# A change to a kernel

A Trainium2 kernel in raw Bass. Each change is traced through the code before it is run; then its result is given, and at the end why.

## The inputs

From the reference program:

~~~python
D_MODEL = 2048
BATCH = 1
SEQ = 256
DEPTH = 1
D_MIX = D_MODEL
CONV_WIDTH = D_MIX // 4
CONV_GROUPS = 4
CONV_GROUP_DIM = CONV_WIDTH // CONV_GROUPS
CONV_K = 3
ATTN_HEAD_DIM = 64
ATTN_HEADS = (D_MIX // 4) // ATTN_HEAD_DIM
ATTN_KV_HEADS = 2
ATTN_WIDTH = ATTN_HEADS * ATTN_HEAD_DIM
ATTN_KV_WIDTH = ATTN_KV_HEADS * ATTN_HEAD_DIM
WINDOW = 128
ATTN_BLOCK = 128
GDN_HEAD_DIM = 128
GDN_WIDTH = D_MIX - CONV_WIDTH - ATTN_WIDTH
GDN_HEADS = GDN_WIDTH // GDN_HEAD_DIM
GDN_CONV_K = 4
GDN_CHUNK = 64
D_FF = 4 * D_MODEL
EPS = 1e-6
IN_SPLITS = (CONV_WIDTH, CONV_WIDTH, CONV_WIDTH,
             ATTN_WIDTH, ATTN_KV_WIDTH, ATTN_KV_WIDTH,
             GDN_WIDTH, GDN_WIDTH, GDN_WIDTH, GDN_WIDTH,
             GDN_HEADS, GDN_HEADS)
D_IN = sum(IN_SPLITS)
kernel_name = "hybrid_parallel_heads_conv_swa_gdn"
_drawn_inputs = setup_inputs
def setup_inputs(seed: int = 0) -> dict:
    key = jax.random.key(seed)
    ks = jax.random.split(key, 18)
    f32 = jnp.float32
    def nrm(k, shape, scale):
        return jax.random.normal(k, shape, f32) * scale
    def gain(k, shape):
        return 1.0 + 0.05 * jax.random.normal(k, shape, f32)
    dt = jnp.exp(jax.random.uniform(ks[12], (DEPTH, GDN_HEADS), f32, math.log(1e-3), math.log(1e-1)))
    return {
        "x": nrm(ks[0], (BATCH, SEQ, D_MODEL), 1.0),
        "norm1_g": gain(ks[1], (DEPTH, D_MODEL)),
        "w_in": nrm(ks[2], (DEPTH, D_MODEL, D_IN), D_MODEL ** -0.5),
        "conv_w": nrm(ks[3], (DEPTH, CONV_K, CONV_WIDTH), CONV_K ** -0.5),
        "conv_out_g": gain(ks[4], (DEPTH, CONV_WIDTH)),
        "q_norm_g": gain(ks[5], (DEPTH, ATTN_HEAD_DIM)),
        "k_norm_g": gain(ks[6], (DEPTH, ATTN_HEAD_DIM)),
        "attn_sinks": nrm(ks[7], (DEPTH, ATTN_HEADS), 1.0),
        "attn_out_g": gain(ks[8], (DEPTH, ATTN_WIDTH)),
        "gdn_conv_w": nrm(ks[9], (DEPTH, GDN_CONV_K, 3 * GDN_WIDTH), GDN_CONV_K ** -0.5),
        "gdn_A_log": jnp.log(jax.random.uniform(ks[10], (DEPTH, GDN_HEADS), f32, 1.0, 16.0)),
        "gdn_dt_bias": dt + jnp.log(-jnp.expm1(-dt)),
        "gdn_norm_g": gain(ks[11], (DEPTH, GDN_HEAD_DIM)),
        "w_out": nrm(ks[13], (DEPTH, D_MIX, D_MODEL), D_MIX ** -0.5),
        "norm2_g": gain(ks[14], (DEPTH, D_MODEL)),
        "w_up": nrm(ks[15], (DEPTH, D_MODEL, D_FF), D_MODEL ** -0.5),
        "w_down": nrm(ks[16], (DEPTH, D_FF, D_MODEL), D_FF ** -0.5),
    }
def setup_inputs(seed=0):
    import zlib
    import numpy as np
    out = dict(_drawn_inputs(seed))
    spreads = {}
    factors = {'conv_out_g': 2.78, 'attn_sinks': 64.0, 'attn_out_g': 2.87, 'gdn_norm_g': 2.981}
    for name, (base, spread) in spreads.items():
        noise = np.random.default_rng([zlib.crc32(name.encode()), seed]).standard_normal(out[name].shape)
        drawn = base * np.exp(spread * noise) if base else spread * noise
        out[name] = __import__('jax').numpy.asarray(drawn.astype(out[name].dtype))
    for name, factor in factors.items():
        out[name] = (out[name] * factor).astype(out[name].dtype)
    return out
~~~

## The kernel

This version passes the check below. Parts that the changes do not touch are left out, as marked.

~~~python
from contextlib import ExitStack
from math import log
import concourse.bass as bass
from concourse import mybir
F32 = mybir.dt.float32
F32R = mybir.dt.float32r
ALU = mybir.AluOpType
ACT = mybir.ActivationFunctionType
AX_X = mybir.AxisListType.X
P = 128
EPS = 1e-6
NEG = -1e30
# ... lines 13 to 15 left out
def build(nc, x, norm1_g, w_in, conv_w, conv_out_g, q_norm_g, k_norm_g, attn_sinks, attn_out_g,
          gdn_conv_w, gdn_A_log, gdn_dt_bias, gdn_norm_g, w_out, norm2_g, w_up, w_down, out):
    S, D = x.shape[1], x.shape[2]
    FF = w_up.shape[2]
    MT = S // P
    KT = D // P
    NB = 512
    CT = NB // P
    KPC = 2
    CPB = KT // KPC
# ... lines 26 to 30 left out
    KV = 2
    HG, DG = gdn_A_log.shape[1], gdn_norm_g.shape[1]
# ... lines 33 to 41 left out
    BLOCKS = [("kv", AT_K), ("aq", AT_Q),
# ... lines 43 to 55 left out
    C_LOOP = C_MLP + CPB
    PER = CPB + NCB * CPG
# ... lines 58 to 61 left out
    assert PER % RING == 0 and C_LOOP % RING == 0
    A_KV = CPB + 1
    A_Q = 2 * CPB
# ... lines 65 to 74 stand in the diff
        def sb(name, shape, dt=F32):
            return ctx.enter_context(nc.sbuf_tensor(name, shape, dt))
        def sem(name):
# ... lines 78 to 81 left out
        x_sb = sb("x_sb", [P, MT, D])
# ... lines 83 to 87 left out
        tok = sb("tok", [P, MT, NB])
        fm_a = sb("fm_a", [P, CT, S])
        fm_b = sb("fm_b", [P, CT, S])
        buf = [sb(f"buf{i}", [P, 2 * NB]) for i in range(4)]
        buf += [x_sb[:, i // 2, (i % 2) * 2 * NB:(i % 2 + 1) * 2 * NB] for i in range(4)]
        half = [sb(f"half{i}", [P, NB]) for i in range(6)]
        ident = sb("ident", [P, P])
        ones = sb("ones", [P, P])
        ones_r = sb("ones_r", [P, P], F32R)
        pair_ones_r = sb("pair_ones_r", [P, P], F32R)
        upper = sb("upper", [P, P])
# ... lines 99 to 105 stand in the diff
        rows_b = half[0][0:56, P:2 * P]
        rows_n = half[0][0:KT, 2 * P:3 * P]
        cols_a = sb("cols_a", [P, 96])
        cols_b = sb("cols_b", [P, 56])
        heads_bc = sb("heads_bc", [P, 3, HG])
        ss = sb("ss", [P, MT, NCB])
        ssum = sb("ssum", [P, MT])
        rstd = sb("rstd", [P, MT])
        ba = sb("ba", [P, MT, BA])
        sc = [sb(f"sc{i}", [P, HG, MT]) for i in range(12)]
# ... lines 116 to 124 left out
        side = ctx.enter_context(nc.psum_tensor("side", [P, 4, NB], F32))
# ... lines 126 to 134 left out
        const_step = sem("const_step")
# ... lines 136 to 147 left out
        att_pT, att_pT1, att_pT0, att_o, att_oe, att_on = (sem(n) for n in (
            "att_pT", "att_pT1", "att_pT0", "att_o", "att_oe", "att_on"))
        cm_a, cm_prod, cm_first, cm_step, cm_out, cm_sq, cm_sum, cm_ln, cm_rs, cm_on = (sem(n) for n in (
            "cm_a", "cm_prod", "cm_first", "cm_step", "cm_out", "cm_sq", "cm_sum", "cm_ln", "cm_rs", "cm_on"))
        z_silu, z_prod = sem("z_silu"), sem("z_prod")
        ones_ready = sem("ones_ready")
        att_full, att_lo, cm_sqhi, cm_sqlo = (sem(n) for n in ("att_full", "att_lo", "cm_sqhi", "cm_sqlo"))
# ... lines 155 to 166 stand in the diff
            "hid_relu", "hid_turned", "hid_sq", "hid_hi", "hid_lo"))
        x_dram = x.rearrange("o (m p) d -> (o p) m d", p=P)
        out_dram = out.rearrange("o (m p) d -> (o p) m d", p=P)
# ... lines 170 to 177 left out
        def side_ps(i):
            return side[:, 2 * i:2 * i + 2].rearrange("p m n -> p (m n)")
        def tiles(t, n):
            return t.rearrange("p (a b) -> p a b", a=n)
        def over(t, n):
            return t.unsqueeze(1).to_broadcast([P, n, t.shape[1]])
# ... lines 184 to 186 left out
        vals = tiles(buf[1][:, NB:NB + MT * KV * DA], MT)
        p1 = tiles(buf[2][:], 4)
        p0 = tiles(half[0][:], 4)
        def turn_ps(which, j):
            if which == 0:
                return (side_ps(0), pair_ps(1), side_ps(1), side_ps(0))[j]
# ... lines 193 to 198 stand in the diff
        def block_ps(b):
            return side_ps(0) if b == NBLK - 1 else pair_ps(b % 2)
        def tap(b, k, t):
            first = {"gq": 0, "gk": HG, "gv": 2 * HG}[BLOCKS[b][0]]
            return k * GC_TILES + first + CT * ((b - 2) // 3) + t
        def raw_value(c):
            return 16 * (c // RING + 1) + 16 * min(c // RING + 1, CPB // RING)
        block = ctx.enter_context(nc.Block())
        @block.sync
        def _(sp):
# ... lines 209 to 253 left out
                             x_sb[:, :, n * NB:(n + 1) * NB]).then_inc(out_stored, 16)
            for m in range(MT):
# ... lines 256 to 262 stand in the diff
            def step(ins):
                steps[0] += 1
                ins.then_inc(const_step, 1)
                pool.wait_ge(const_step, steps[0])
            def where(t, base, pattern, mult, fill, op=ALU.is_ge):
                step(pool.affine_select(out=t, in_=t, compare_op=op, fill=fill, base=base,
                                        pattern=pattern, channel_multiplier=mult))
            step(pool.memset(ident[:], 1.0))
            where(ident[:], 0, [[-1, P]], 1, 0.0, ALU.is_equal)
            step(pool.memset(eps_col[:], EPS))
# ... lines 273 to 281 left out
            for i, v in enumerate((gdn_A_log, gdn_dt_bias, attn_sinks)):
                pool.dma_start(heads_bc[:, i], v[0].partition_broadcast(P)).then_inc(heads_loaded, 16)
            step(pool.memset(q_scale[:], -0.5 * log(DG)))
            step(pool.memset(ones[:], 1.0))
            step(pool.memset(upper[:], 1.0))
            where(upper[:], 0, [[1, P]], -1, 0.0)
            step(pool.memset(upper_add[:], 0.0))
            where(upper_add[:], 0, [[1, P]], -1, NEG)
            step(pool.memset(pair_ones[:], 0.0))
            step(pool.memset(pair_ones[0:DA, 0:DA], 1.0))
            step(pool.memset(pair_ones[DA:P, DA:P], 1.0))
# ... lines 293 to 307 stand in the diff
                if b == 0:
                    pool.wait_ge(att_on, 1)
                    pool.wait_ge(att_scores, KV)
                else:
                    pool.wait_ge(gdn_Y, 6 * b)
# ... lines 313 to 315 left out
            pool.wait_ge(att_oe, KV)
            square_of(buf[5], flat(fm_b[:]), att_full)
            squares_of_keys_and_queries(0)
            for b in range(2):
                h = slice(4 * b, 4 * b + 4)
                units = 2 * CT
                pool.wait_ge(gate_dve, 13)
                if b == 0:
                    pool.wait_ge(att_scores, KV)
                    pool.wait_ge(att_o, KV)
                else:
                    pool.wait_ge(gdn_Y, 6 * b)
# ... lines 328 to 348 stand in the diff
                else:
                    squares_of_keys_and_queries(1)
# ... lines 351 to 354 left out
        def _(act):
            def hi(loaded, slot, n=NB, used=None):
# ... lines 357 to 359 left out
                act.activation(w_hi[:, slot, :, 0:n], raw[:, slot, :, 0:n], ACT.Copy).then_inc(hi_ready, 1)
# ... lines 361 to 363 left out
            def inverse_root(ps, tmp, scale, waited, value, ln_sem, out_sem, bias=0.0):
                act.wait_ge(waited, value)
                act.activation(tmp, ps, ACT.Ln, scale=scale, bias=eps_col[:, 0:1]).then_inc(ln_sem, 1)
                act.wait_ge(ln_sem, value)
                act.activation(tmp, tmp, ACT.Exp, scale=-0.5, bias=bias).then_inc(out_sem, 1)
# ... lines 369 to 392 left out
            def mixed(order, first, src, gain, waited, value):
                act.wait_ge(waited, value)
                if gain is None:
                    act.activation(mix_hi[:, first:first + CT], src[:], ACT.Copy).then_inc(mix_hi_ready, 1)
# ... lines 397 to 401 left out
            def copy_block(b):
                act.wait_ge(chunk_done, after(b))
# ... lines 404 to 417 left out
            def side_work(c):
# ... lines 419 to 450 left out
                for kv in range(KV):
# ... lines 452 to 461 left out
                    if c == a + 6:
                        act.wait_ge(att_pT, kv + 1)
                        act.activation(buf[3][:], side_ps(0), ACT.Copy).then_inc(att_pT1, 1)
                    if c == a + 7:
                        act.wait_ge(att_o, kv + 1)
                        act.activation(fm_b[:, 2 * kv:2 * kv + 2].rearrange("p r (m q) -> p m r q", m=MT),
                                       side[:, 3].rearrange("p (m r q) -> p m r q", m=MT, r=2),
                                       ACT.Copy).then_inc(att_oe, 1)
                if c == A_NORM:
                    act.wait_ge(att_oe, KV)
# ... lines 472 to 499 left out
                if c == after(AT_CC) + 1:
                    act.wait_ge(blk_turned, AT_CC + 1)
                    act.activation(flat(fm_a[:]), pair_ps(AT_CC % 2), ACT.Copy).then_inc(cm_a, 1)
# ... lines 503 to 517 left out
                if c == after(AT_CB) + 5:
                    mixed(1, 0, fm_b, CO, cm_on, 1)
                for i in range(2):
                    b = AT_Z + i
                    if c == after(b) + 1:
                        act.wait_ge(blk_turned, b + 1)
# ... lines 524 to 536 stand in the diff
            def gdn(i, s):
                k_t, q_t, v_t = qkv[i]
                if s == 1:
                    if i:
                        act.wait_ge(gdn_on, i)
                    inverse_root(side_ps(0), buf[2][:], 1.0, gdn_sum, 2 * i + 1, gdn_ln, gdn_rs)
                if s == 2:
                    inverse_root(side_ps(1), buf[3][:], 1.0, gdn_sum, 2 * i + 2, gdn_ln, gdn_rs, bias=q_scale[:, 0:1])
                if s == 3:
                    act.wait_ge(gdn_grow, i + 1)
                    act.activation(tiles(half[0][:], CT),
                                   side_ps(0).rearrange("p (h m t) -> p h m t", h=CT, m=MT)[:, :, 1],
                                   ACT.Exp).then_inc(gdn_eg, 1)
# ... lines 550 to 582 stand in the diff
            hi_of(0)
            act.wait_ge(cols_ready, 1)
            for j in range(2):
                piece(0, j)
                hi_of(j + 1)
            act.wait_ge(const_step, 3)
            for c in range(C_LOOP):
                if c < CPB or c >= C_OUT:
# ... lines 591 to 605 left out
            def square_hidden(value):
                act.wait_ge(hid_turned, value)
                act.activation(flat(fm_a[:]), side_ps(1), ACT.Square).then_inc(hid_sq, 1)
            def hidden_hi(value):
                act.wait_ge(hid_sq, value)
                act.activation(mix_hi[:, 0:CT], fm_a[:], ACT.Copy).then_inc(hid_hi, 1)
            relu(C_LOOP)
            square_hidden(1)
            def turn(it, last=False):
                for s in range(PER):
# ... lines 616 to 624 left out
                    if last and s == CPB + 5:
                        act.wait_ge(hid_sq, FB)
                        act.activation(mix_hi[:, CT:2 * CT], fm_a[:], ACT.Copy).then_inc(hid_hi, 1)
# ... lines 628 to 633 left out
        def _(dve):
            def lo(ready, slot, n=NB):
                dve.wait_ge(hi_ready, ready)
                dve.tensor_tensor(w_lo[:, slot, :, 0:n], raw[:, slot, :, 0:n],
                                  w_hi[:, slot, :, 0:n].bitcast(F32), ALU.subtract).then_inc(lo_ready, 1)
# ... lines 639 to 641 left out
            def square(which, n):
# ... lines 643 to 650 left out
                dve.tensor_tensor_reduce(fm_a[:, 2:4].rearrange("p a b -> p (a b)"), cols, cols, 1.0, 0.0,
                                         ALU.mult, ALU.add, ss[:, 1, n:n + 1]).then_inc(ss_dve, 1)
            def sum_of_squares(which):
                dve.wait_ge(ss_act, NCB * (which + 1))
                dve.wait_ge(ss_dve, NCB * (which + 1))
                dve.tensor_reduce(ssum[:], ss[:], AX_X, ALU.add).then_inc(ssum_ready, 1)
            def piece(which, j):
                ps = turn_ps(which, j)
                for t in range(CT):
                    k = CT * j + t
                    if t % KPC == 0:
                        dve.wait_ge(h_hi_ready, which * CPB + k // KPC + 1)
# ... lines 663 to 667 left out
            def mixed(order, first, src, gain):
                dve.wait_ge(mix_hi_ready, order + 1)
                if gain is None:
                    dve.tensor_tensor(mix_lo[:, first:first + CT], src[:],
                                      mix_hi[:, first:first + CT].bitcast(F32), ALU.subtract).then_inc(mix_lo_ready, 1)
# ... lines 673 to 677 left out
            def add_group(done, pair, n):
                dve.wait_ge(chunk_done, done)
                cols = x_sb[:, :, n * NB:(n + 1) * NB]
                dve.tensor_tensor(cols, main[:, pair], cols, ALU.add).then_inc(group_added, 1)
# ... lines 682 to 689 left out
            def side_work(c):
# ... lines 691 to 705 left out
                if c == A_KV + 2:
                    dve.wait_ge(att_rs, 1)
                    dve.scalar_tensor_tensor(att_k, pair_ps(0)[:, 0:NB], cols_b[:, KG:KG + 1], buf[4][:, 0:NB],
                                             ALU.mult, ALU.mult).then_inc(att_qk, 1)
# ... lines 710 to 739 left out
                if c == A_Q + 2:
                    dve.wait_ge(att_rs, 2)
                    dve.scalar_tensor_tensor(buf[0][:], pair_ps(1), cols_b[:, QG:QG + 1], buf[4],
                                             ALU.mult, ALU.mult).then_inc(att_qk, 1)
                    dve.wait_ge(att_qk, 2)
                    dve.engine_nop().then_inc(pair_free, 1)
                for kv in range(KV):
# ... lines 747 to 757 left out
                    if c == a + 2:
# ... lines 759 to 765 left out
                        dve.tensor_scalar(nmx[:], mxs[:], -1.0, None, ALU.mult).then_inc(att_nm, 1)
# ... lines 767 to 772 left out
                    if c == a + 4:
                        dve.wait_ge(att_exp, kv + 1)
                        dve.tensor_tensor(dsum[:], den[:], es[:], ALU.add).then_inc(att_den, 1)
# ... lines 776 to 779 left out
                        dve.tensor_tensor(p0, p0, along(rden[:, 4:8], P), ALU.mult).then_inc(att_p, 1)
                    if c == a + 6:
                        dve.wait_ge(att_pT, kv + 1)
                        dve.tensor_copy(half[1][:], side[:, 2]).then_inc(att_pT0, 1)
                if c == A_NORM + 1:
# ... lines 785 to 787 left out
                    dve.tensor_tensor(rest, buf[5], rounded.bitcast(F32), ALU.subtract).then_inc(att_lo, 1)
                if c == A_NORM + 2:
                    dve.wait_ge(att_rs, 3)
                    dve.tensor_tensor(flat(fm_b[:]), flat(fm_b[:]), buf[4], ALU.mult).then_inc(att_on, 1)
# ... lines 792 to 811 left out
                if c == after(AT_CX) + 1:
                    dve.wait_ge(blk_turned, AT_CX + 1)
                    dve.wait_ge(cm_a, 1)
                    dve.tensor_tensor(flat(fm_a[:]), pair_ps(AT_CX % 2), flat(fm_a[:]), ALU.mult).then_inc(cm_prod, 1)
# ... lines 816 to 831 left out
                if c == after(AT_CB) + 1:
                    dve.wait_ge(blk_turned, AT_CB + 1)
                    dve.wait_ge(cm_step, 2)
                    dve.tensor_tensor(flat(fm_b[:]), pair_ps(AT_CB % 2), flat(fm_b[:]), ALU.mult).then_inc(cm_out, 1)
                if c == after(AT_CB) + 2:
# ... lines 837 to 839 left out
                    dve.tensor_tensor(rest, flat(fm_a[:]), rounded.bitcast(F32), ALU.subtract).then_inc(cm_sqlo, 1)
                if c == after(AT_CB) + 4:
                    dve.wait_ge(cm_rs, 1)
                    dve.engine_nop().then_inc(pair_free, 1)
                    dve.tensor_tensor(flat(fm_b[:]), flat(fm_b[:]), flat(tok[:]), ALU.mult).then_inc(cm_on, 1)
                if c == after(AT_CB) + 5:
                    mixed(1, 0, fm_b, CO)
                for i in range(2):
                    b = AT_Z + i
                    if b == NBLK - 1 and c == after(b):
                        dve.wait_ge(blk_copied, NBLK)
                        dve.engine_nop().then_inc(pair_free, 1)
                    if c == after(b) + 2:
                        dve.wait_ge(z_silu, i + 1)
                        if b < NBLK - 1:
                            dve.engine_nop().then_inc(pair_free, 1)
                        dve.wait_ge(gdn_on, i + 1)
# ... lines 857 to 862 stand in the diff
                h = slice(4 * i, 4 * i + 4)
                if s == 0:
                    for n in range(2):
# ... lines 866 to 868 left out
                        dve.tensor_tensor(rest, (buf[4], buf[0][:])[n], rounded.bitcast(F32), ALU.subtract).then_inc(gdn_sqlo, 1)
                if s == 2:
                    dve.wait_ge(gdn_rs, 2 * i + 1)
                    dve.tensor_tensor(flat(k_t[:]), flat(k_t[:]), buf[2][:], ALU.mult).then_inc(gdn_kn, 1)
                if s == 3:
                    dve.wait_ge(gdn_rs, 2 * i + 2)
                    dve.tensor_tensor(flat(q_t[:]), flat(q_t[:]), buf[3][:], ALU.mult).then_inc(gdn_qn, 1)
                    dve.wait_ge(gdn_eg, i + 1)
                    if i == 0:
                        dve.wait_ge(att_scores, KV)
                    else:
                        dve.wait_ge(gdn_Y, 6 * i)
                    dve.tensor_tensor(tiles(buf[0][:], units), tiles(side_ps(0), units), over(upper_add[:], units),
                                      ALU.add).then_inc(gdn_rm, 1)
                if s == 4:
# ... lines 884 to 886 left out
                    dve.tensor_tensor(buf[3][:], side_ps(1), flat(k_t[:]), ALU.mult).then_inc(gdn_kb, 1)
                if s == 5:
                    dve.wait_ge(gdn_vT, i + 1)
                    dve.tensor_tensor(tiles(buf[6], units), tiles(side_ps(0), units), along(flat(beta[:, h]), P),
                                      ALU.mult).then_inc(gdn_vb, 1)
# ... lines 892 to 894 left out
                    dve.tensor_tensor(tiles(half[1][:], CT), kb, tiles(half[0][:], CT), ALU.mult).then_inc(gdn_kbe, 1)
                    dve.tensor_tensor(tiles(half[2][:], CT), q_t[:, :, P:S], tiles(half[0][:], CT),
                                      ALU.mult).then_inc(gdn_kbe, 1)
                if s == 6:
                    dve.wait_ge(gdn_gram, i + 1)
                    dve.wait_ge(gdn_dec, i + 1)
                    dve.tensor_tensor(buf[4], side_ps(1), buf[0][:], ALU.mult).then_inc(gdn_AT, 1)
                if s == 7:
                    dve.wait_ge(gdn_qk, i + 1)
                    dve.tensor_tensor(buf[5], side_ps(0), buf[0][:], ALU.mult).then_inc(gdn_QKT, 1)
                if s == 8:
                    dve.wait_ge(gdn_ktok, i + 1)
# ... lines 907 to 936 stand in the diff
            dve.wait_ge(cols_turned, 1)
            dve.tensor_copy(cols_b[:, N1:N1 + KT], main[:, 0, 0, 0:KT]).then_inc(cols_ready, 1)
# ... lines 939 to 942 left out
            for c in range(C_LOOP):
                if c < CPB or c >= C_OUT:
# ... lines 945 to 954 left out
            def hidden_lo(value):
                dve.wait_ge(hid_hi, value)
                dve.tensor_tensor(mix_lo[:, 0:CT], fm_a[:], mix_hi[:, 0:CT].bitcast(F32),
                                  ALU.subtract).then_inc(hid_lo, 1)
            def turn(it, last=False):
                for s in range(PER):
# ... lines 961 to 966 left out
                    if last and s == CPB + 6:
                        dve.wait_ge(hid_hi, FB)
                        dve.tensor_tensor(mix_lo[:, CT:2 * CT], fm_a[:], mix_hi[:, CT:2 * CT].bitcast(F32),
                                          ALU.subtract).then_inc(hid_lo, 1)
# ... lines 971 to 979 left out
            for m in range(MT):
                cols = x_sb[:, m, D - NB:D]
                dve.tensor_tensor(cols, main[:, (G_MLP + NCB) % 2, m], cols, ALU.add).then_inc(group_added, 1)
        @block.tensor
        def _(pe):
# ... lines 985 to 999 left out
            def turn_piece(which, j):
# ... lines 1001 to 1004 left out
                else:
# ... lines 1006 to 1008 left out
                    if j > 1:
                        pe.wait_ge(h_lo_ready, CPB + CPG * (j - (j == 2)))
# ... lines 1011 to 1045 left out
            def side_work(c):
# ... lines 1047 to 1054 left out
                if c == 6:
                    pe.wait_ge(h_lo_ready, 3 * CPG)
                    pe.wait_ge(rows_loaded, 16 * 9)
                    pe.transpose(side[:, 3, 0:NROWS_B], rows_b[0:NROWS_B, :],
                                 ident[0:NROWS_B, 0:NROWS_B]).then_inc(cols_turned, 1)
                    pe.wait_ge(convw_loaded, 16)
                    pe.transpose(side[:, 3, P:P + 96], rows_a, ident[0:96, 0:96]).then_inc(cols_turned, 1)
                if c == A_KV + 1:
                    pe.wait_ge(att_sq, 1)
                    pe.wait_ge(const_step, N_CONST)
# ... lines 1065 to 1070 left out
                if c == A_Q + 1:
                    pe.wait_ge(att_sq, 2)
                    pe.wait_ge(att_rs, 1)
                    sums(side_ps(0), pair_ones, buf[4]).then_inc(att_sum, 1)
                for kv in range(KV):
# ... lines 1076 to 1099 left out
                    if c == a + 6:
# ... lines 1101 to 1111 left out
                        ins.then_inc(att_o, 1)
                if c == A_NORM + 1:
                    pe.wait_ge(att_lo, 1)
                    pe.wait_ge(ones_ready, 1)
                    split_sums(side_ps(0), pair_ones_r, *sq_parts(3)).then_inc(att_sum, 1)
                for i in range(2):
                    gdn(i, c - GDN_START[i])
                if c == after(AT_CB) + 2:
                    pe.wait_ge(cm_sqlo, 1)
                    split_sums(pair_ps(AT_CB % 2), ones_r, *sq_parts(3)).then_inc(cm_sum, 1)
            def gdn(i, s):
                k_t, q_t, v_t = qkv[i]
                units = [(h, m) for h in range(CT) for m in range(MT)]
                def unit(t, h, m):
# ... lines 1126 to 1131 stand in the diff
                    if i:
                        pe.wait_ge(gdn_oln, i)
                    pe.wait_ge(gdn_sqlo, 2 * i + 1)
                    split_sums(side_ps(0), ones_r, *sq_parts(2)).then_inc(gdn_sum, 1)
                    pe.wait_ge(gdn_sqlo, 2 * i + 2)
                    split_sums(side_ps(1), ones_r, *sq_parts(3)).then_inc(gdn_sum, 1)
                if s == 2:
                    pe.wait_ge(gate_dve, 13)
                    pe.wait_ge(gdn_ln, 2 * i + 1)
                    for h, m in units:
                        ins = pe.transpose(unit(side_ps(0), h, m), column(gcum, h, m), ident[:])
# ... lines 1143 to 1154 left out
                if s == 5:
                    pe.wait_ge(gdn_kb, i + 1)
                    for h, m in units:
                        ins = pe.matmul(unit(side_ps(1), h, m), k_t[:, h, m * P:(m + 1) * P],
                                        unit(buf[3], h, m), start=True, stop=True)
                    ins.then_inc(gdn_gram, 1)
                if s == 6:
                    pe.wait_ge(gdn_vb, i + 1)
                    pe.wait_ge(gdn_qn, i + 1)
                    for h, m in units:
                        ins = pe.matmul(unit(side_ps(0), h, m), k_t[:, h, m * P:(m + 1) * P],
                                        q_t[:, h, m * P:(m + 1) * P], start=True, stop=True)
                    ins.then_inc(gdn_qk, 1)
                if s == 7:
                    pe.wait_ge(gdn_AT, i + 1)
# ... lines 1170 to 1222 stand in the diff
                    for h in range(CT):
# ... lines 1224 to 1249 stand in the diff
            turn_piece(0, 0)
            pe.wait_ge(norm1_loaded, 16)
            pe.transpose(main[:, 0, 0, 0:KT], rows_n, ident[0:KT, 0:KT]).then_inc(cols_turned, 1)
            turn_piece(0, 1)
            pe.wait_ge(cols_ready, 1)
            for c in range(C_OUT):
                b, k = c // CPB, c % CPB
# ... lines 1257 to 1282 left out
            for k in range(CPB):
                pe.wait_ge(h_lo_ready, CPB + max(k + 1, 2 * CPG))
# ... lines 1285 to 1323 left out
~~~

## The check

Each version is built for the chip and then run in the instruction-level simulator with its race detector on. The run must end, and the outputs must be finite and agree with the reference within bounds. A version can fail by a data race, a semaphore race, a deadlock, NaN or inf, wrong values, a read of memory that it has not written, or a refusal by the build. The simulator fills memory that was never written with NaN and refuses most reads of bytes that still belong to an earlier tile. The race detector takes semaphore waits and drains, with what follows from them, as order. Queue order serves between TensorE's matmuls and transposes, except in the row-tile case below; on another engine it does not order a compute instruction's write after an earlier compute instruction's read, whatever the distance. It also counts as data races, when nothing orders them, two engines on one PSUM bank and 32-partition quadrant, reads included; two matmuls from different row tiles of one tiling mode into one bank and quadrant; and two Pool instructions in which different Q7 cores both read or both write the same 16 partitions, the cores being counted from each operand's start partition. A wait on an engine's compute instruction covers its earlier compute instructions. Most reads of SBUF or PSUM bytes last written under another tensor's name are refused, padding included.

## Change 1, to the kernel above

~~~diff
--- before.py
+++ after.py
@@ -65,10 +65,9 @@
     A_HEADS = A_Q + 3
     A_STEPS = 8
     A_NORM = A_HEADS + KV * A_STEPS
-    GDN_START = [5 * CPB + 6, 5 * CPB + 6 + 28]
+    GDN_START = [5 * CPB + 6, 5 * CPB + 6 + 29]
     SILU_AT = [5 * CPB + 2, 8 * CPB + 2]
     LEVELS = 7
-    HP = P // 2
     def after(b):
         return CPB * (b + 1)
     with ExitStack() as ctx:
@@ -99,7 +98,8 @@
         pair_ones = sb("pair_ones", [P, P])
         upper_add = sb("upper_add", [P, P])
         band = sb("band", [P, 2 * P])
-        level = sb("level", [P, LEVELS - 1, P])
+        joins = sb("joins", [P, LEVELS, P])
+        halves = sb("halves", [P, LEVELS - 1, P])
         eps_col = sb("eps_col", [P, 1])
         q_scale = sb("q_scale", [P, 1])
         rows_a = half[0][0:96, 0:P]
@@ -155,12 +155,12 @@
         mix_hi_ready, mix_lo_ready = sem("mix_hi_ready"), sem("mix_lo_ready")
         (gdn_sq, gdn_sqhi, gdn_sqlo, gdn_sum, gdn_ln, gdn_rs, gdn_kn, gdn_qn, gdn_grow, gdn_brow, gdn_rm, gdn_rm2,
          gdn_eg, gdn_dec, gdn_kb, gdn_vT, gdn_vb, gdn_kbe, gdn_gram, gdn_qk, gdn_AT, gdn_QKT, gdn_ktok,
-         gdn_kdec, gdn_tmp, gdn_MT0, gdn_Mps, gdn_M0, gdn_Al, gdn_Y, gdn_Ysb, gdn_upd, gdn_M, gdn_MTps, gdn_MT, gdn_MTlast,
+         gdn_kdec, gdn_Ab, gdn_comb, gdn_combT, gdn_part0, gdn_inv, gdn_half, gdn_invT, gdn_turned, gdn_Al, gdn_Y, gdn_Ysb, gdn_upd, gdn_MT,
          gdn_v0ps, gdn_v0, gdn_Sps, gdn_S, gdn_o0, gdn_kSps, gdn_r1, gdn_v1ps, gdn_v1, gdn_o1ps, gdn_o1,
          gdn_osq, gdn_osqhi, gdn_osqlo, gdn_osum, gdn_oln, gdn_ors, gdn_on) = (sem("gdn_" + n) for n in (
             "sq", "sqhi", "sqlo", "sum", "ln", "rs", "kn", "qn", "grow", "brow", "rm", "rm2",
             "eg", "dec", "kb", "vT", "vb", "kbe", "gram", "qk", "AT", "QKT", "ktok",
-            "kdec", "tmp", "MT0", "Mps", "M0", "Al", "Y", "Ysb", "upd", "M", "MTps", "MT", "MTlast",
+            "kdec", "Ab", "comb", "combT", "part0", "inv", "half", "invT", "turned", "Al", "Y", "Ysb", "upd", "MT",
             "v0ps", "v0", "Sps", "S", "o0", "kSps", "r1", "v1ps", "v1", "o1ps", "o1",
             "osq", "osqhi", "osqlo", "osum", "oln", "ors", "on"))
         hid_relu, hid_turned, hid_sq, hid_hi, hid_lo = (sem(n) for n in (
@@ -193,6 +193,15 @@
             return (side_ps(1), side_ps(0), side_ps(1), side_ps(1))[j]
         def turn_slot(n):
             return C_LAST_QUAD + CPG * n + CPG + (1 if n < NCB - 1 else 2)
+        comb = buf[2][:, 0:NB]
+        y_sb = buf[2][:, NB:2 * NB]
+        inv = buf[3][:, 0:NB]
+        inv_part = buf[3][:, NB:2 * NB]
+        inv_turned = half[0][:]
+        def part(l):
+            return buf[1][:, (l % 2) * NB:(l % 2 + 1) * NB]
+        def token_tile(t, m):
+            return t.rearrange("p (h m t) -> p h m t", h=CT, m=MT)[:, :, m]
         def sq_parts(quad):
             quad_tiles = slice(CT * quad, CT * (quad + 1))
             return flat(mix_hi[:, quad_tiles]), flat(mix_lo[:, quad_tiles])
@@ -256,7 +265,7 @@
                 sp.wait_ge(group_added, G_MLP + NCB * FB + m)
                 sp.dma_start(out_dram[:, m, D - NB:D], x_sb[:, m, D - NB:D]).then_inc(out_stored, 16)
             sp.wait_ge(out_stored, 16 * (NCB - 1 + MT))
-        N_CONST = 16 + 3 * (LEVELS - 1)
+        N_CONST = 15 + 5 * LEVELS + 3 * (LEVELS - 1)
         @block.gpsimd
         def _(pool):
             steps = [0]
@@ -293,15 +302,22 @@
             step(pool.memset(band[:], 0.0))
             where(band[:, 0:P], -1, [[1, P]], -1, NEG)
             where(band[:, P:2 * P], 0, [[-1, P]], 1, NEG)
-            step(pool.memset(level[:], 0.0))
-            for l in range(LEVELS - 1):
+            for l in range(LEVELS):
                 w = 2 ** l
-                blocks = level[:, l].rearrange("p (n h w) -> p n h w", h=2, w=w)
-                step(pool.memset(blocks[:, :, 1, :], 1.0))
                 n = P // (2 * w)
-                upper_half = blocks[:, :, 1, :]
-                where(upper_half, 0, [[-2 * w, n], [0, w]], 1, 0.0)
-                where(upper_half, w - 1, [[2 * w, n], [0, w]], -1, 0.0)
+                step(pool.memset(joins[:, l], 1.0))
+                blocks = joins[:, l].rearrange("p (n h w) -> p n h w", h=2, w=w)
+                for j in range(2):
+                    first = (1 - j) * w
+                    where(blocks[:, :, j, :], -first, [[-2 * w, n], [0, w]], 1, 0.0)
+                    where(blocks[:, :, j, :], first + w - 1, [[2 * w, n], [0, w]], -1, 0.0)
+            for l in range(1, LEVELS):
+                w = 2 ** l
+                n = P // (2 * w)
+                step(pool.memset(halves[:, l - 1], 1.0))
+                blocks = halves[:, l - 1].rearrange("p (n h w) -> p n h w", h=2, w=w)
+                where(blocks[:, :, 0, :], 0, [[-2 * w, n], [-1, w]], 1, 0.0)
+                where(blocks[:, :, 1, :], w, [[2 * w, n], [1, w]], -1, 0.0)
             def square_of(dst, src, out_sem):
                 pool.tensor_tensor(dst, src, src, ALU.mult).then_inc(out_sem, 1)
             def squares_of_keys_and_queries(b):
@@ -328,21 +344,16 @@
                 pool.wait_ge(gdn_rm, b + 1)
                 pool.tensor_tensor(tiles(buf[0][:], units), tiles(buf[0][:], units),
                                    along(flat(gcum[:, h]), P), ALU.subtract).then_inc(gdn_rm2, 1)
-                pool.wait_ge(gdn_AT, b + 1)
-                pool.tensor_tensor(tiles(buf[1][:], units), tiles(buf[4], units),
-                                   over(level[:, 0], units), ALU.mult).then_inc(gdn_tmp, 1)
-                pool.wait_ge(gdn_tmp, b + 1)
-                pool.tensor_tensor(tiles(buf[7], units), over(ident[:], units),
-                                   tiles(buf[1][:], units), ALU.subtract).then_inc(gdn_MT0, 1)
-                for l in range(1, LEVELS - 1):
-                    if l == 1:
-                        pool.wait_ge(gdn_MT0, b + 1)
-                    elif l == 2:
-                        pool.wait_ge(gdn_QKT, b + 1)
-                    else:
+                pool.wait_ge(gdn_comb, b + 1)
+                if b == 1:
+                    pool.wait_ge(gdn_osqlo, b)
+                for l in range(1, LEVELS):
+                    if l == 2:
+                        pool.wait_ge(gdn_inv, LEVELS * b + 1)
+                    elif l > 2:
                         pool.wait_ge(gdn_Y, 6 * b + l - 2)
-                    pool.tensor_tensor(tiles(buf[l % 2][:], units), tiles(buf[4], units),
-                                       over(level[:, l], units), ALU.mult).then_inc(gdn_Al, 1)
+                    pool.tensor_tensor(tiles(part(l), CT), tiles(comb, CT), over(joins[:, l], CT),
+                                       ALU.mult).then_inc(gdn_Al, 1)
                 if b == 1:
                     pool.wait_ge(cm_out, 1)
                     square_of(flat(fm_a[:]), flat(fm_b[:]), cm_sq)
@@ -524,13 +535,13 @@
                         if i == 1:
                             act.wait_ge(mix_lo_ready, 3)
                         act.activation(flat(fm_a[:]), block_ps(b), ACT.Silu).then_inc(z_silu, 1)
-                    if c == after(b) - (3, 1)[i]:
+                    if c == after(b) - (3, 0)[i]:
                         act.preload_act_table_set(SILU)
                     if c == after(b) + 2 + 3 * i:
                         act.preload_act_table_set(LN_EXP)
                     if c == after(b) + 3:
                         mixed(2 + i, 2 * CT + CT * i, fm_a, None, z_prod, i + 1)
-                if c == GDN_START[1] + 26:
+                if c == GDN_START[1] + 27:
                     act.wait_ge(gdn_o1ps, 2)
                     act.wait_ge(gdn_r1, 2)
                     act.dma_start(x_sb[:], x_dram).then_inc(x_back, 16)
@@ -550,33 +561,23 @@
                 if s == 5:
                     act.wait_ge(gdn_rm2, i + 1)
                     act.activation(buf[0][:], buf[0][:], ACT.Exp).then_inc(gdn_dec, 1)
-                if s == 9:
-                    act.wait_ge(gdn_Mps, i + 1)
-                    act.wait_ge(gdn_kbe, 2 * i + 2)
-                    act.activation(buf[3][:], side_ps(0), ACT.Copy).then_inc(gdn_M0, 1)
                 for l in range(1, LEVELS):
                     if s == 8 + 2 * l:
-                        if l > 1:
-                            act.wait_ge(gdn_MTps, 5 * i + l - 1)
-                            act.activation(buf[7], side_ps(1), ACT.Copy).then_inc(gdn_MT, 1)
                         act.wait_ge(gdn_Y, 6 * i + l)
-                        if l < LEVELS - 1:
-                            act.activation(buf[2][:], side_ps(0), ACT.Copy).then_inc(gdn_Ysb, 1)
-                        else:
-                            act.activation(buf[2][HP:P, 0:NB], side[HP:P, 0], ACT.Copy).then_inc(gdn_Ysb, 1)
-                if s == 22:
+                        act.activation(y_sb, side[:, 0], ACT.Copy).then_inc(gdn_Ysb, 1)
+                if s == 23:
                     act.wait_ge(gdn_v0ps, i + 1)
                     act.activation(half[4][:], side[:, 0], ACT.Copy).then_inc(gdn_v0, 1)
-                if s == 25:
+                if s == 26:
                     act.wait_ge(gdn_v1ps, i + 1)
                     act.activation(half[4][:], side[:, 0], ACT.Copy).then_inc(gdn_v1, 1)
-                if s == 26:
+                if s == 27:
                     act.wait_ge(gdn_o1ps, i + 1)
                     act.activation(q_t[:, :, P:S], tiles(side[:, 1], CT), ACT.Copy).then_inc(gdn_o1, 1)
                     act.wait_ge(gdn_o1, i + 1)
                     act.wait_ge(gdn_o0, i + 1)
                     act.activation(sq_parts(3 * i)[0], flat(q_t[:]), ACT.Square).then_inc(gdn_osqhi, 1)
-                if s == 28:
+                if s == 29:
                     inverse_root(side_ps(1), buf[2][:], 1.0 / DG, gdn_osum, i + 1, gdn_oln, gdn_ors)
             act.dma_start(rows_n, norm1_g.rearrange("o (t n) -> (o t) n", n=P)).then_inc(norm1_loaded, 16)
             act.preload_act_table_set(LN_EXP)
@@ -857,6 +858,10 @@
                         dve.tensor_tensor(flat(fm_a[:]), flat(fm_a[:]), flat(qkv[i][1][:]), ALU.mult).then_inc(z_prod, 1)
                     if c == after(b) + 3:
                         mixed(2 + i, 2 * CT + CT * i, fm_a, None)
+            def half_of_inverse(i, l):
+                dve.wait_ge(gdn_inv, LEVELS * i + l)
+                dve.tensor_tensor(tiles(inv_part, CT), tiles(inv, CT), over(halves[:, l - 1], CT),
+                                  ALU.mult).then_inc(gdn_half, 1)
             def gdn(i, s):
                 k_t, q_t, v_t = qkv[i]
                 units = 2 * CT
@@ -907,30 +912,56 @@
                     dve.wait_ge(gate_act, 3)
                     dve.tensor_tensor(tiles(half[3][:], CT), tiles(side[:, 2], CT), along(kdecay[:, h], P),
                                       ALU.mult).then_inc(gdn_kdec, 1)
+                    dve.wait_ge(gdn_Ab, i + 1)
+                    dve.wait_ge(gdn_AT, i + 1)
+                    dve.tensor_tensor(tiles(comb, CT), token_tile(buf[4], 0), tiles(side[:, 3], CT),
+                                      ALU.add).then_inc(gdn_comb, 1)
+                if s == 9:
+                    if i == 0:
+                        dve.wait_ge(const_step, N_CONST)
+                        dve.wait_ge(att_o, KV)
+                    else:
+                        dve.wait_ge(gdn_osqlo, i)
+                    dve.wait_ge(gdn_combT, i + 1)
+                    dve.tensor_tensor(tiles(part(0), CT), tiles(side[:, 0], CT), over(joins[:, 0], CT),
+                                      ALU.mult).then_inc(gdn_part0, 1)
+                    dve.wait_ge(gdn_part0, i + 1)
+                    dve.wait_ge(gdn_kbe, 2 * i + 2)
+                    dve.tensor_tensor(tiles(inv, CT), over(ident[:], CT), tiles(part(0), CT),
+                                      ALU.subtract).then_inc(gdn_inv, 1)
+                    half_of_inverse(i, 1)
                 for l in range(1, LEVELS):
+                    if s == 8 + 2 * l:
+                        dve.wait_ge(gdn_invT, LEVELS * i + l)
+                        dve.tensor_tensor(tiles(inv_turned, CT), tiles(side[:, 1], CT), over(halves[:, l - 1], CT),
+                                          ALU.mult).then_inc(gdn_turned, 1)
                     if s == 9 + 2 * l:
                         dve.wait_ge(gdn_upd, 6 * i + l)
+                        dve.wait_ge(gdn_half, 6 * i + l)
+                        dve.tensor_tensor(inv, inv, side[:, 2], ALU.subtract).then_inc(gdn_inv, 1)
                         if l < LEVELS - 1:
-                            if l == 1:
-                                dve.wait_ge(gdn_M0, i + 1)
-                            dve.tensor_tensor(buf[3][:], buf[3][:], side_ps(1), ALU.subtract).then_inc(gdn_M, 1)
-                        else:
-                            dve.tensor_scalar(tiles(buf[7], units)[0:HP, :, HP:P], tiles(side[:, 2], units)[0:HP],
-                                              -1.0, None, ALU.mult).then_inc(gdn_MTlast, 1)
-                if s == 23:
+                            half_of_inverse(i, l + 1)
+                if s == 22:
+                    dve.wait_ge(gdn_invT, LEVELS * (i + 1))
+                    dve.wait_ge(gdn_inv, LEVELS * (i + 1))
+                    dve.tensor_tensor(token_tile(buf[7], 0), tiles(side[:, 1], CT), over(upper[:], CT),
+                                      ALU.mult).then_inc(gdn_MT, 1)
+                    dve.tensor_tensor(token_tile(buf[7], 1), tiles(inv, CT), over(upper[:], CT),
+                                      ALU.mult).then_inc(gdn_MT, 1)
+                if s == 24:
                     dve.wait_ge(gdn_Sps, i + 1)
                     dve.tensor_copy(half[5][:], side[:, 1]).then_inc(gdn_S, 1)
                     dve.tensor_copy(q_t[:, :, 0:P], tiles(side[:, 2], CT)).then_inc(gdn_o0, 1)
-                if s == 24:
+                if s == 25:
                     dve.wait_ge(gdn_kSps, i + 1)
                     vb = buf[6].rearrange("p (h m t) -> p h m t", h=CT, m=MT)[:, :, 1]
                     dve.tensor_tensor(tiles(half[0][:], CT), vb, tiles(side[:, 3], CT), ALU.subtract).then_inc(gdn_r1, 1)
-                if s == 27:
+                if s == 28:
                     dve.wait_ge(gdn_osq, i + 1)
                     dve.wait_ge(gdn_osqhi, i + 1)
                     rounded, rest = sq_parts(3 * i)
                     dve.tensor_tensor(rest, buf[1][:], rounded.bitcast(F32), ALU.subtract).then_inc(gdn_osqlo, 1)
-                if s == 28:
+                if s == 29:
                     dve.wait_ge(gdn_ors, i + 1)
                     dve.scalar_tensor_tensor(flat(q_t[:]), flat(q_t[:]), cols_b[:, GN:GN + 1], buf[2][:],
                                              ALU.mult, ALU.mult).then_inc(gdn_on, 1)
@@ -1126,6 +1157,10 @@
                     return t[:, (2 * h + m) * P:(2 * h + m + 1) * P]
                 def head(t, h):
                     return t[:, h * P:(h + 1) * P]
+                def turn_inverse():
+                    for h in range(CT):
+                        ins = pe.transpose(head(side[:, 1], h), head(inv, h), ident[:])
+                    ins.then_inc(gdn_invT, 1)
                 def column(t, h, m):
                     return t[:, 4 * i + h, m:m + 1].to_broadcast([P, P])
                 if s == 0:
@@ -1170,53 +1205,44 @@
                     for h in range(CT):
                         ins = pe.transpose(head(side[:, 2], h), k_t[:, h, 0:P], ident[:])
                     ins.then_inc(gdn_ktok, 1)
+                    for h in range(CT):
+                        ins = pe.transpose(head(side[:, 3], h), unit(buf[4], h, 1), ident[:])
+                    ins.then_inc(gdn_Ab, 1)
                 if s == 8:
-                    pe.wait_ge(gdn_MT0, i + 1)
+                    pe.wait_ge(gdn_comb, i + 1)
                     pe.wait_ge(gdn_QKT, i + 1)
-                    for h, m in units:
-                        ins = pe.transpose(unit(side_ps(0), h, m), unit(buf[7], h, m), ident[:])
-                    ins.then_inc(gdn_Mps, 1)
+                    for h in range(CT):
+                        ins = pe.transpose(head(side[:, 0], h), head(comb, h), ident[:])
+                    ins.then_inc(gdn_combT, 1)
                 for l in range(1, LEVELS):
                     if s == 7 + 2 * l:
-                        if l == 1:
-                            pe.wait_ge(gdn_M0, i + 1)
-                        else:
-                            pe.wait_ge(gdn_M, 5 * i + l - 1)
-                            for h, m in units:
-                                ins = pe.transpose(unit(side_ps(1), h, m), unit(buf[3], h, m), ident[:])
-                            ins.then_inc(gdn_MTps, 1)
-                        if l < LEVELS - 1:
-                            pe.wait_ge(gdn_Al, 5 * i + l)
-                            for h, m in units:
-                                ins = pe.matmul(unit(side_ps(0), h, m), unit(buf[l % 2], h, m), unit(buf[3], h, m),
-                                                start=True, stop=True)
-                        else:
-                            for u, (h, m) in enumerate(units):
-                                ins = pe.matmul(side[HP:P, 0, u * HP:(u + 1) * HP], unit(buf[4], h, m)[0:HP, HP:P],
-                                                unit(buf[3], h, m)[0:HP, 0:HP], start=True, stop=True)
+                        pe.wait_ge(gdn_inv, LEVELS * i + l)
+                        turn_inverse()
+                        pe.wait_ge(gdn_half, 6 * i + l)
+                        pe.wait_ge(gdn_Al, 6 * i + l)
+                        for h in range(CT):
+                            ins = pe.matmul(head(side[:, 0], h), head(part(l), h), head(inv_part, h),
+                                            start=True, stop=True)
                         ins.then_inc(gdn_Y, 1)
                     if s == 8 + 2 * l:
                         if l == 1:
                             pe.wait_ge(gdn_kdec, i + 1)
-                        else:
-                            pe.wait_ge(gdn_MT, 5 * i + l - 1)
+                        pe.wait_ge(gdn_turned, 6 * i + l)
                         pe.wait_ge(gdn_Ysb, 6 * i + l)
-                        if l < LEVELS - 1:
-                            for h, m in units:
-                                ins = pe.matmul(unit(side_ps(1), h, m), unit(buf[7], h, m), unit(buf[2], h, m),
-                                                start=True, stop=True)
-                        else:
-                            for u, (h, m) in enumerate(units):
-                                ins = pe.matmul(side[0:HP, 2, u * HP:(u + 1) * HP], buf[2][HP:P, u * HP:(u + 1) * HP],
-                                                unit(buf[7], h, m)[HP:P, HP:P], start=True, stop=True)
+                        for h in range(CT):
+                            ins = pe.matmul(head(side[:, 2], h), head(inv_turned, h), head(y_sb, h),
+                                            start=True, stop=True)
                         ins.then_inc(gdn_upd, 1)
                 if s == 21:
-                    pe.wait_ge(gdn_MTlast, i + 1)
+                    pe.wait_ge(gdn_inv, LEVELS * (i + 1))
+                    turn_inverse()
+                if s == 22:
+                    pe.wait_ge(gdn_MT, 2 * (i + 1))
                     for h in range(CT):
                         ins = pe.matmul(head(side[:, 0], h), unit(buf[7], h, 0), unit(buf[6], h, 0),
                                         start=True, stop=True)
                     ins.then_inc(gdn_v0ps, 1)
-                if s == 22:
+                if s == 23:
                     pe.wait_ge(gdn_v0, i + 1)
                     for h in range(CT):
                         pe.matmul(head(side[:, 1], h), head(half[3], h), head(half[4], h), start=True, stop=True)
@@ -1224,26 +1250,26 @@
                         ins = pe.matmul(head(side[:, 2], h), head(half[4], h), unit(buf[5], h, 0),
                                         start=True, stop=True)
                     ins.then_inc(gdn_Sps, 1)
-                if s == 23:
+                if s == 24:
                     pe.wait_ge(gdn_S, i + 1)
                     for h in range(CT):
                         ins = pe.matmul(head(side[:, 3], h), head(half[1], h), head(half[5], h),
                                         start=True, stop=True)
                     ins.then_inc(gdn_kSps, 1)
-                if s == 24:
+                if s == 25:
                     pe.wait_ge(gdn_r1, i + 1)
                     for h in range(CT):
                         ins = pe.matmul(head(side[:, 0], h), unit(buf[7], h, 1), head(half[0], h),
                                         start=True, stop=True)
                     ins.then_inc(gdn_v1ps, 1)
-                if s == 25:
+                if s == 26:
                     pe.wait_ge(gdn_v1, i + 1)
                     for h in range(CT):
                         pe.matmul(head(side[:, 1], h), head(half[5], h), head(half[2], h), start=True, stop=False)
                         ins = pe.matmul(head(side[:, 1], h), head(half[4], h), unit(buf[5], h, 1),
                                         start=False, stop=True)
                     ins.then_inc(gdn_o1ps, 1)
-                if s == 27:
+                if s == 28:
                     pe.wait_ge(gdn_osqlo, i + 1)
                     split_sums(side_ps(1), ones_r, *sq_parts(3 * i)).then_inc(gdn_osum, 1)
             pe.wait_ge(const_step, 2)
~~~

### Trace

1. Diff inventory.
- `GDN_START[1]` becomes 75 with CPB = 16/2 = 8; `HP` goes.
- `level` [P,6,P] is replaced by `joins` [P,7,P] and `halves` [P,6,P], a growth of 3584 bytes a partition.
- Semaphores: seven removed (tmp, MT0, Mps, M0, M, MTps, MTlast), eight added. The tuple and the string list agree in order.
- Views: `comb`, `y_sb` in buf[2]; `inv`, `inv_part` in buf[3]; `inv_turned` in half[0]; `part(l)` in halves of buf[1].
- `N_CONST` and the Pool mask loops change.
- Pool makes `part(1..6)`; ACT only copies Y; its table preload and x reload move.
- DVE makes comb, part(0), inv, masks and MT.
- PE uses side banks 0 to 3 with [P,512] products; later steps move by one.

2. Constants. `joins` issues 1 memset and 4 selects per level: 5·7 = 35. `halves` issues 3·6 = 18. With 15 others, N_CONST = 68, as written. The old sum 16+18 counted one whole-`level` memset, hence 15 now. For l=0, j=0, w=1: column 2n keeps row 2n+1; j=1: column 2n+1 keeps row 2n. For l=6 the two off-diagonal 64-blocks remain. `halves` keeps p >= col in first-half columns and p <= col in second-half columns.

3. Is the algebra right? buf[4] holds A^T, upper, per tile. comb = A0^T (upper) + A1 (lower); its diagonal is masked by every join. combT gives `inv` = I − join 0, so the lower half carries M0 and the upper half M1^T. Y = part^T·inv_part gives A0_21·M0_11 and A1^T_12·M1^T_22. `inv_turned`^T is M1^T_11 in the first half and M0_22 in the second. The product is both updates at once, and `inv, inv, side[:, 2], ALU.subtract` applies them. Off-block entries of inv are still zero at each level, so the unbounded triangular masks do no harm. At the end, inv^T·upper is M0^T and inv·upper is M1^T: the two lhsT operands wanted in buf[7].

4. Counts. Per i: inv 1+6 = 7, half 6, Al 6, Y 6, turned 6, upd 6, invT 6+1 = 7, MT 2. For i=1, l=1: inv 8, half 7, Al 7, invT 8. Last: inv 14 at s=21, invT 14 at s=22, MT 4. All match the waits.

5. buf[1]. part(1) writes columns 512 to 1023, where `vals` lies; Pool has passed `att_o, KV`. DVE writes part(0) after the same wait. part(2) reuses slot 0 after inv 7b+1, which follows DVE's read of part(0). part(3) waits Y 6b+1, the reader of part(1); part(6) waits Y 6b+4. For i=1 both writers wait osqlo 1, which covers the read `buf[1][:]` of s=28. No overwrite is early.

6. buf[2] and buf[3]. comb overwrites the k root, read by DVE at s=2; DVE's wait on gdn_AT, a later DVE increment, covers it. `y_sb` at level l waits Y l, and PE issued upd l−1 before that; a wait on PE's Y covers it. inv overwrites the kb product: PE's gram read is covered by DVE's gram wait at s=6, and DVE's own reads by `gdn_kbe, 2 * i + 2`. inv_part for l+1 follows the wait on upd l, hence Y l. The inv update waits `gdn_half`, so DVE's earlier read has ended; PE's transpose of inv precedes upd l. Later, ACT's root into buf[2] at s=29 waits osum, which descends from Y6 and so from Al 6, Pool's last comb read.

7. half[0]. The first turned write comes after kbe; each next one follows upd l. r1 at s=25 follows upd 6. Ordering is complete there.

8. PSUM banks. s=7: PE has waited AT before writing bank 2, and Ab goes to bank 3, read by that same AT. DVE reads bank 2 while PE writes bank 3: separate banks. s=8 waits QKT before bank 0. s=9, l=1: inv 1 covers part(0)'s read of bank 0; bank 1 was freed by QKT; kdec frees bank 2 for upd 1. Middle l=3: inv 3 covers the reads of banks 1 and 2; Ysb 2, waited at s=12, frees bank 0. s=21 to 23: MT 2 frees bank 1, Ysb 6 bank 0, inv 7 bank 2. No bank is shared without an order.

9. Could the queues lock? DVE s=9+2l waits upd of PE's preceding step; PE s=7+2l waits inv and half from DVE's same step; DVE s=10 waits invT from PE s=9, and PE s=10 waits turned. At s=21, 22 the chain runs DVE inv, PE transpose, DVE MT, PE v0. Each edge points to an earlier item in its queue.

10. Does the longer Pool loop delay cm_sq into a cycle? Pool's l=6 waits Y 10, issued by PE at s=15, c = 90. DVE's and PE's cm sum steps fall at `after(AT_CB) + 2`, also 90 if CB is block 10 (the BLOCKS list is partly left out). In PE's code `gdn(i, c - GDN_START[i])` stands before that step, so Y4 leaves first. DVE must first do s=15, updating inv for l=3 and making half 4; its gdn call is in omitted lines. All places for it before the printed `after(AT_CB) + 2` body keep the order, and the same-shaped PE code puts it there. Y4 then frees Pool, then DVE, then PE.

11. Tail: i=1 has PE s=28 at 103 and ACT/DVE s=29 at 104. With z as block 12, after = 104, gdn_on is wanted at 106. The last block uses banks 0 and 1; PE's s=28 osqlo wait already descends from ACT's copies of v1 and o1. The SILU preload falls at 104 beside the Ln/Exp root; the ACT gdn call's place is left out, though printed order leaves room only before the z loop. The x reload still waits o1ps 2 and r1 2, after the last reads of buf[6] and buf[7].

12. Operands. Every DVE op has at most one PSUM input, SBUF inputs start at partition 0, Pool touches SBUF only. Total SBUF and semaphore counts cannot be formed from the printed lines; growth is 3.5 KiB and one semaphore.

13. Weighing. No fault was found. The riskiest access is part(0) and part(2) sharing buf[1], closed by `pool.wait_ge(gdn_inv, LEVELS * b + 1)`; next is the tight c=90 chain, closed by PE's gdn call standing first. The forecast is a pass, with residual doubt in the omitted lines.

Verdict before the run: it passes the check (chance of passing: 83 in 100).

### Result

The version passed the check.

## Why change 1 passed

A near version deadlocked:

~~~text
DeadlockException: Deadlock detected!
simulate(): machine quiescent with 52 timeline(s) still parked — deadlock:
  core 0 I-1786: parked on SemWait { wait: SyncWait { sync_type: semaphore, id: 141, ant_name: Some("att_rs"), wait_mode: sem_ge_imm, wait_value: Some(1), wait_reg: None }, receive_overhead_ns: 7 }
  core 0 I-2913: parked on SemWait { wait: SyncWait { sync_type: semaphore, id: 117, ant_name: Some("const_step"), wait_mode: sem_ge_imm, wait_value: Some(69), wait_reg: None }, receive_overhead_ns: 29 }
[cut]
~~~

From that version to this one:

~~~diff
--- before.py
+++ after.py
@@ -266,5 +266,5 @@
                 sp.dma_start(out_dram[:, m, D - NB:D], x_sb[:, m, D - NB:D]).then_inc(out_stored, 16)
             sp.wait_ge(out_stored, 16 * (NCB - 1 + MT))
-        N_CONST = 16 + 5 * LEVELS + 3 * (LEVELS - 1)
+        N_CONST = 15 + 5 * LEVELS + 3 * (LEVELS - 1)
         @block.gpsimd
         def _(pool):
~~~

The easiest line to get wrong was the hand-kept total `N_CONST = 15 + 5 * LEVELS + 3 * (LEVELS - 1)`. Every Pool memset and select printed in the setup goes through `step`, which adds one to `const_step` (the `heads_bc` loads raise `heads_loaded` instead), and `pe.wait_ge(const_step, N_CONST)` and the new `dve.wait_ge(const_step, N_CONST)` wait for the whole total. A ge-wait above the last increment can never be met; that rule follows from the code.

The old 16 included the single `step(pool.memset(level[:], 0.0))`, which this change deletes. The 15 others remain. Each `joins` level issues one memset and four selects, 5·7 = 35; each `halves` level one memset and two selects, 3·6 = 18. That makes 68 increments and N_CONST = 68.

The near version kept 16, so it asked for 69, and its message shows a wait parked on `const_step` with `wait_value: Some(69)`. Likely that is PE's wait at `A_KV + 1`, which stands before the attention sums; the wait on `att_rs` for 1, likely DVE's at `A_KV + 2`, then starves. The message names neither engine. Too small a total could let a mask reader start before its mask is written, where no other wait covers it (not run).

On a chip. No chip run of this version is shown, and a pass in the simulator leaves that open.

The trace in hindsight. Step 2 decided it: it recounted 35 + 18 + 15 = 68 and explained why 16 became 15. Step 13 named other accesses, part(0) with part(2) and the c = 90 chain, as riskiest, though the near version broke on the constant.

Step 10 rested on left-out lines: the place of DVE's gdn call and CB as block 10. Step 11 took z as block 12 likewise, and step 12 could not form the space total. The pass settles these doubts for the simulator: no deadlock, no race, and the kernel builds.

To carry over. When a change adds or removes setup instructions that each bump a semaphore, recount every increment loop by loop against the hand-written total that other engines wait for, including a lone memset deleted along with its buffer.
